# A change to a kernel

A Trainium2 kernel in Tile. Each change is traced through the code before it is run; then its result is given, and at the end why.

## The inputs

From the reference program:

~~~python
D_MODEL = 2048
BATCH = 1
SEQ = 256
DEPTH = 1
GRID_W = 64
CTX_LEN = 256
CONV_WIDTH = D_MODEL // 2
CONV_TAPS = 3
N_DIFF_HEADS = 8
DIFF_HEAD_DIM = 64
ATTN_WIDTH = N_DIFF_HEADS * 2 * DIFF_HEAD_DIM
ROPE_THETA = 10000.0
AXIS_ROT = DIFF_HEAD_DIM // 2
Q_BLOCK = 128
RMS_EPS = 1e-6
QK_SCALE = DIFF_HEAD_DIM ** -0.5
A_OFF = 0
Q_OFF = A_OFF + 4 * CONV_WIDTH
K_OFF = Q_OFF + ATTN_WIDTH
V_OFF = K_OFF + ATTN_WIDTH
ZB_OFF = V_OFF + ATTN_WIDTH
G_OFF = ZB_OFF + ATTN_WIDTH
PROJ_COLS = G_OFF + 2 * D_MODEL
kernel_name = "hybrid_shortconv_diffattn_dit_block"
_drawn_inputs = setup_inputs
def setup_inputs(seed: int = 0) -> dict:
    key = jax.random.key(seed)
    ks = jax.random.split(key, 14)
    f32 = jnp.float32
    x = jax.random.normal(ks[0], (BATCH, SEQ, D_MODEL), f32)
    c = jax.random.normal(ks[1], (BATCH, D_MODEL), f32)
    ctx = jax.random.normal(ks[2], (BATCH, CTX_LEN, D_MODEL), f32)
    c_ctx = jax.random.normal(ks[3], (D_MODEL,), f32)
    w_ada = jax.random.normal(ks[4], (DEPTH, D_MODEL, 3 * D_MODEL), f32) * (0.5 * D_MODEL ** -0.5)
    b_ada = jax.random.normal(ks[5], (DEPTH, 3 * D_MODEL), f32) * 0.01
    w_in = jax.random.normal(ks[6], (DEPTH, D_MODEL, PROJ_COLS), f32) * (D_MODEL ** -0.5)
    conv_w = jax.random.normal(ks[7], (DEPTH, CONV_TAPS, CONV_WIDTH), f32) * (CONV_TAPS ** -0.5)
    diff_lambda = jax.random.normal(ks[8], (DEPTH, 4, DIFF_HEAD_DIM), f32) * 0.1
    subln_w = 1.0 + 0.01 * jax.random.normal(ks[9], (DEPTH, 2 * DIFF_HEAD_DIM), f32)
    w_out_a = jax.random.normal(ks[10], (DEPTH, CONV_WIDTH, D_MODEL), f32) * (CONV_WIDTH ** -0.5)
    w_out_b = jax.random.normal(ks[11], (DEPTH, ATTN_WIDTH, D_MODEL), f32) * (ATTN_WIDTH ** -0.5)
    w_o = jax.random.normal(ks[12], (DEPTH, D_MODEL, D_MODEL), f32) * (D_MODEL ** -0.5)
    final_norm_w = 1.0 + 0.01 * jax.random.normal(ks[13], (D_MODEL,), f32)
    return {"x": x, "c": c, "ctx": ctx, "c_ctx": c_ctx, "w_ada": w_ada, "b_ada": b_ada,
            "w_in": w_in, "conv_w": conv_w, "diff_lambda": diff_lambda, "subln_w": subln_w,
            "w_out_a": w_out_a, "w_out_b": w_out_b, "w_o": w_o, "final_norm_w": final_norm_w}
def setup_inputs(seed=0):
    import zlib
    import numpy as np
    out = dict(_drawn_inputs(seed))
    spreads = {}
    factors = {'b_ada': 7.352, 'diff_lambda': 8.0, 'subln_w': 8.0, 'final_norm_w': 5.563}
    for name, (base, spread) in spreads.items():
        noise = np.random.default_rng([zlib.crc32(name.encode()), seed]).standard_normal(out[name].shape)
        drawn = base * np.exp(spread * noise) if base else spread * noise
        out[name] = __import__('jax').numpy.asarray(drawn.astype(out[name].dtype))
    for name, factor in factors.items():
        out[name] = (out[name] * factor).astype(out[name].dtype)
    return out
~~~

## The kernel

This version passes the check below.

~~~python
import math
from contextlib import ExitStack
import numpy as np
import concourse.bass as bass
import concourse.tile as tile
from concourse import mybir
from concourse._compat import with_exitstack
F32 = mybir.dt.float32
F32R = mybir.dt.float32r
BF16 = mybir.dt.bfloat16
AF = mybir.ActivationFunctionType
ALU = mybir.AluOpType
AX = mybir.AxisListType
P = 128
D = 2048
T = 256
KT = D // P
GROUPS = [(k, 1) for k in range(4)] + [(k, 2) for k in range(4, 16, 2)]
CONVW = 1024
NH = 8
HD = 64
A_XA, A_GB, A_GC, A_ZA = 0, 1024, 2048, 3072
Q_OFF, K_OFF, V_OFF, ZB_OFF, G_OFF = 4096, 5120, 6144, 7168, 8192
EPS = 1e-6
QK_SCALE = HD ** -0.5
LAM_INIT = 0.8 - 0.6 * math.exp(0.0)
C_ID, C_ONE, C_COS, C_SIN = 0, 128, 256, 512
C_ALL = 768
RAWB, ADAB, T1B = 6, 6, 3
AHEAD = 4
ATT0, ATTS = 4, 4
KEEP, LAG = 8, 3
WARM = 20
STAT = 2
GLAG = 4
SC = 3
FIRST = (0, 0, 5, 7)
def shape_constants():
    f = np.float32
    rows = T // 64
    row = np.repeat(np.arange(rows, dtype=f), 64)
    col = np.tile(np.arange(64, dtype=f), rows)
    inv = np.power(f(10000.0), -np.arange(0, 32, 2, dtype=f) / f(32)).astype(f)
    ar, ac = row[:, None] * inv, col[:, None] * inv
    ang = np.concatenate([ar, ar, ac, ac], axis=-1).astype(f)
    cos, sin = np.cos(ang).astype(f), np.sin(ang).astype(f)
    sign = np.where((np.arange(64) % 32) < 16, f(-1), f(1))
    k = np.zeros((P, C_ALL), f)
    k[:, C_COS:C_COS + T] = np.concatenate([cos.T, cos.T], 0)
    k[:, C_SIN:C_SIN + T] = np.concatenate([(sin * sign).T, (sin * sign).T], 0)
    k[:, C_ONE:C_ONE + P] = 1.0
    k[:, C_ID:C_ID + P] = np.eye(P, dtype=f)
    return k
@with_exitstack
def block_kernel(ctx: ExitStack, tc: tile.TileContext, x, c, cx, c_ctx, w_ada, b_ada, w_in, conv_w,
                 diff_lambda, subln_w, w_out_a, w_out_b, w_o, final_w, consts, out):
    nc = tc.nc
    V, A, G, E = nc.vector, nc.scalar, nc.gpsimd, nc.tensor
    one = ctx.enter_context(tc.tile_pool(name="one", bufs=1))
    wp = ctx.enter_context(tc.tile_pool(name="wp", bufs=4))
    sm = ctx.enter_context(tc.tile_pool(name="sm", bufs=2))
    early = ExitStack()
    p1 = early.enter_context(tc.tile_pool(name="p1", bufs=2))
    ps = ctx.enter_context(tc.tile_pool(name="ps", bufs=8, space=bass.MemoryType.PSUM))
    def bank(name):
        return ps.tile([P, 512], F32, tag="bank", name=name)
    specs, made = {}, {}
    def later(name, shape, tag, dtype=F32):
        specs[name] = (shape, dtype, tag)
        def get():
            if name not in made:
                made[name] = one.tile(shape, dtype, tag=tag, name=name)
            return made[name]
        return get
    plan = []
    def do(fn, *args):
        plan.append((None, lambda _, fn=fn, args=args: fn(*args)))
    def use(spec, fn):
        plan.append((spec, fn))
    def split(raw, hi, lo):
        A.copy(hi, raw)
        V.tensor_tensor(lo, raw, hi.bitcast(F32), op=ALU.subtract)
    def piece(w, k0, nk, c0, name, dst=None):
        return (w, k0, nk, c0, 512, name, True, dst)
    def rawpiece(w, k0, nk, c0, width, name, take=None):
        return (w, k0, nk, c0, width, name, False, take)
    room = {True: RAWB, False: ADAB}
    def run_plan():
        loads = [s for s, _ in plan if s is not None]
        kind = [s[6] or s[3] >= 2 * D for s in loads]
        queue = {t: [n for n in range(len(loads)) if kind[n] == t] for t in (True, False)}
        open_, raws, parts = {True: 0, False: 0}, {}, {}
        state = {"split": 0}
        def advance(done):
            while True:
                n = state["split"]
                if n in raws and n < done + AHEAD:
                    name, two, dst = loads[n][5:]
                    if two:
                        nk = loads[n][2]
                        hi, lo = dst() if dst else (wp.tile([P, nk, 512], F32R, tag="hi", name=f"hi_{name}"),
                                                    wp.tile([P, nk, 512], F32R, tag="lo", name=f"lo_{name}"))
                        split(raws.pop(n), hi, lo)
                        parts[n] = (hi, lo)
                        open_[True] -= 1
                    elif dst:
                        dst(raws.pop(n))
                        parts[n] = None
                        open_[kind[n]] -= 1
                    else:
                        parts[n] = raws.pop(n)
                    state["split"] += 1
                    continue
                ready = [q[0] for t, q in queue.items() if q and open_[t] < room[t]]
                if not ready:
                    return
                n = min(ready)
                w, k0, nk, c0, width, name = loads[n][:6]
                pool, tag = (wp, "raw") if kind[n] else (p1, "ada")
                raw = pool.tile([P, nk, width], F32, tag=tag, name=f"raw_{name}", bufs=RAWB if pool is wp else ADAB)
                nc.sync.dma_start(raw, w[k0 * P:(k0 + nk) * P, c0:c0 + width].rearrange("(k p) n -> p k n", p=P))
                raws[n] = raw
                queue[kind[n]].pop(0)
                open_[kind[n]] += 1
        n = 0
        for spec, fn in plan:
            if spec is None:
                fn(None)
            else:
                advance(n)
                fn(parts.pop(n))
                if not spec[6] and not spec[7]:
                    open_[kind[n]] -= 1
                n += 1
    cst = one.tile([P, C_COS], F32, name="cst")
    rot = one.tile([P, 2 * T], F32, tag="rot", name="rot")
    nc.scalar.dma_start(cst, consts[:, 0:C_COS])
    cosT, sinT = rot[:, 0:T], rot[:, T:2 * T]
    ones, ident = cst[:, C_ONE:C_ONE + P], cst[:, C_ID:C_ID + P]
    half = D // 2
    xins = {}
    def load_tokens(s, t):
        for n in range(2):
            if s == 0:
                if n == 0:
                    whole = one.tile([P, 2, half], F32, tag=f"vv{t}", name=f"xin{s}{t}")
                xin = whole[:, n]
            else:
                pool, tag, bufs = ((wp, "raw", RAWB), (wp, "raw", RAWB), (p1, "ada", ADAB), (p1, "hctx", 2))[t * 2 + n]
                xin = pool.tile([P, half], F32, tag=tag, name=f"xin{s}{t}{n}", bufs=bufs)
            nc.sync.dma_start(xin, (x, cx)[s][0, t * P:(t + 1) * P, n * half:(n + 1) * half])
            xins[s, t, n] = xin
    for t in range(2):
        load_tokens(0, t)
    H = one.tile([P, KT, 2, T], F32R, name="H")
    hc = {}
    NC, NV = 32, 73
    cv = one.tile([NC, P], F32, tag="kT0", name="cv")
    vec = one.tile([NV, P], F32, tag="kT1", name="vec")
    nc.scalar.dma_start(cv[0:16, :], c.rearrange("b (k p) -> (b k) p", p=P))
    nc.scalar.dma_start(cv[16:32, :], c_ctx.rearrange("(k p) -> k p", p=P))
    nc.scalar.dma_start(vec[0:48, :], b_ada.rearrange("b (k p) -> (b k) p", p=P))
    nc.scalar.dma_start(vec[48:72, :], conv_w.rearrange("b t (k p) -> (b t k) p", p=P))
    nc.scalar.dma_start(vec[72:73, :], subln_w)
    csg = one.tile([P, 32], F32, name="csg")
    nlam = one.tile([P, 1], F32, name="nlam")
    V.memset(nlam, 1.0)
    A.activation(csg[:, 0:1], nlam, AF.Sigmoid)
    ct = one.tile([P, NC], F32, name="ct")
    vt = one.tile([P, NV], F32, name="vt")
    bT, convT = vt[:, 0:48], vt[:, 48:72]
    subT = one.tile([P, 1], F32, name="subT")
    cT = one.tile([P, P], F32, name="cT")
    cond = cT[:, 0:2 * KT].rearrange("p (k s) -> p k s", s=2)
    G.memset(cT, 0.0)
    warm = bank("warm")
    for n in range(WARM):
        E.matmul(warm[:, 0:P], cT, cT, start=True, stop=True)
    def columns(dst, src, n):
        pt = bank("cols")
        E.transpose(pt[:, :n], src, ident[0:n, 0:n])
        V.tensor_copy(dst, pt[:, :n])
    def condition():
        columns(ct, cv, NC)
        A.activation(csg, ct, AF.Sigmoid)
        V.tensor_tensor(cond.rearrange("p k s -> p s k"), ct.rearrange("p (s k) -> p s k", s=2),
                        csg.rearrange("p (s k) -> p s k", s=2), op=ALU.mult)
        A.activation(nlam, csg[:, 0:1], AF.Sqrt)
    def vectors():
        columns(vt, vec, NV)
        V.tensor_scalar(subT, vt[:, 72:73], 1.0 - LAM_INIT, None, op0=ALU.mult)
    def load_late():
        nc.sync.dma_start(rot, consts[:, C_COS:C_ALL])
        dl = sm.tile([P, 4, HD], F32, tag="b2", name="dl")
        nc.sync.dma_start(dl, diff_lambda.rearrange("b f d -> b (f d)").broadcast_to([P, 4 * HD])
                          .rearrange("p (f d) -> p f d", d=HD))
        dl2 = dl.rearrange("p (a b) d -> p a b d", b=2)
        lam2 = sm.tile([P, 2], F32, tag="lam", name="lam2")
        V.tensor_tensor(dl2[:, :, 0, :], dl2[:, :, 0, :], dl2[:, :, 1, :], op=ALU.mult)
        V.tensor_reduce(lam2, dl2[:, :, 0, :], AX.X, ALU.add)
        A.activation(lam2, lam2, AF.Exp)
        V.tensor_tensor(nlam, lam2[:, 1:2], lam2[:, 0:1], op=ALU.subtract)
        V.tensor_scalar(nlam, nlam, -LAM_INIT, None, op0=ALU.add)
    def rstd_of(ssq, n, width, name, pool=sm):
        w = pool.tile([P, 4, width], F32, tag="rs", name=f"{name}_w")
        v, s, r, t = (w[:, i, :] for i in range(4))
        V.tensor_scalar(v, ssq, 1.0 / n, EPS, op0=ALU.mult, op1=ALU.add)
        A.activation(s, v, AF.Sqrt)
        V.reciprocal(r, s)
        V.tensor_tensor(t, r, r, op=ALU.mult)
        V.scalar_tensor_tensor(t, t, -0.5, v, op0=ALU.mult, op1=ALU.mult)
        V.scalar_tensor_tensor(r, t, 1.5, r, op0=ALU.add, op1=ALU.mult)
        return r
    XT = [one.tile([P, KT // 2, T], F32, tag=f"xt{n}", name=f"XT{n}") for n in range(4)]
    def xt(s, k, n):
        return XT[2 * s + k // 8][:, k % 8:k % 8 + n, :]
    def pair(name):
        return sm.tile([P, 2, T], F32, tag="t1", bufs=T1B, name=name)
    both_rows = pair("rstd")
    rows = [both_rows[:, s, :] for s in range(2)]
    stats = {}
    def transpose_tokens(s):
        ssq = sm.tile([P, 2, 2], F32, tag="ssq", name=f"ssq{s}")
        tot = sm.tile([P, 2], F32, tag="tot", name=f"tot{s}")
        for t in range(2):
            xin = [xins.pop((s, t, n)) for n in range(2)]
            junk = sm.tile([P, 2, half], BF16, tag="b4", name=f"junk{s}{t}")
            for n in range(2):
                V.scalar_tensor_tensor(junk[:, n], xin[n], 1.0, xin[n], op0=ALU.mult, op1=ALU.mult,
                                       accum_out=ssq[:, t, n:n + 1])
            for g in range(KT // 4):
                if (t, g) == (1, STAT):
                    V.tensor_tensor(tot, ssq[:, :, 0], ssq[:, :, 1], op=ALU.add)
                    r = rstd_of(tot, D, 2, f"r{s}")
                pt = bank(f"xt_{s}{t}{g}")
                for i in range(4):
                    E.transpose(pt[:, i * P:(i + 1) * P], xin[g // 2][:, (g % 2 * 4 + i) * P:(g % 2 * 4 + i + 1) * P],
                                ident)
                A.copy(xt(s, g * 4, 4)[:, :, t * P:(t + 1) * P], pt.rearrange("p (k q) -> p k q", q=P))
        diags = pair(f"diag{s}")
        diag = [diags[:, t, 0:P] for t in range(2)]
        for t in range(2):
            V.tensor_scalar(diag[t], ident, r[:, t:t + 1], None, op0=ALU.mult)
        stats[s] = diag
        if s:
            room.update({True: RAWB, False: ADAB})
    def spread_rows(s):
        pr = bank(f"rows{s}")
        for t in range(2):
            E.matmul(pr[:, t * P:(t + 1) * P], ones, stats[s][t], start=True, stop=True)
        A.copy(rows[s], pr[:, 0:T])
    def load_context():
        load_tokens(1, 0)
        load_tokens(1, 1)
    scT = one.tile([P, KT, 2], F32, name="scT")
    shT = one.tile([P, KT, 2], F32, name="shT")
    def ada_items(k0, nk, part):
        width = nk * P
        per = {1: 8, 2: 4, 3: 2, 4: 2}[nk]
        box = {}
        items = []
        def fn(kk):
            def f(raw):
                if kk == 0:
                    box["pa"] = bank(f"ada_{part}_{k0}")
                pa = box["pa"]
                for i in range(per):
                    k = kk + i
                    q = 32 * (k % 4)
                    E.matmul(pa[q:q + 32, 0:width], cT[:, 2 * k:2 * k + 32], raw[:, i, :], start=k < 4, stop=k >= KT - 4)
                if kk + per == KT:
                    box["row"] = sm.tile([P, width], F32, tag="b2", name=f"arow_{part}_{k0}")
                    A.copy(box["row"], pa[:, 0:width])
            return f
        def finish():
            row = box["row"]
            pt = bank(f"adat_{part}_{k0}")
            for i in range(nk):
                E.transpose(pt[:, i * P:(i + 1) * P], row[:, i * P:(i + 1) * P], ident)
            sums = sm.tile([P, nk, 2], F32, tag="adas", name=f"adas_{part}_{k0}")
            V.tensor_reduce(sums, pt[:, 0:width].rearrange("p (k j a) -> p k a j", j=4, a=32)[:, :, 0:2, :], AX.X, ALU.add)
            dst = (shT, scT)[part][:, k0:k0 + nk, :]
            b = bT[:, part * KT + k0:part * KT + k0 + nk].unsqueeze(2).broadcast_to([P, nk, 2])
            V.scalar_tensor_tensor(dst, sums, float(part), b, op0=ALU.add, op1=ALU.add)
        for kk in range(0, KT, per):
            items.append((rawpiece(w_ada[0], kk, per, part * D + k0 * P, width, f"ada{part}_{k0}_{kk}"), fn(kk)))
        return items, finish
    scaled = {}
    def modulate_scale(k0, nk, streams=(0, 1)):
        for s in streams:
            hf = scaled[k0, s] = sm.tile([P, nk, T], F32, tag="b4", name=f"hf{k0}{s}")
            for i in range(nk):
                V.scalar_tensor_tensor(hf[:, i, :], xt(s, k0 + i, 1)[:, 0, :], scT[:, k0 + i, s:s + 1], rows[s],
                                       op0=ALU.mult, op1=ALU.mult)
    def modulate_shift(k0, nk, streams=(0, 1)):
        for s in streams:
            hf, dst = scaled.pop((k0, s)), H[:, k0:k0 + nk]
            if s:
                dst = p1.tile([P, nk, 2, T], F32R, tag="hctx", name=f"hctx{k0}")
                hc.update({k0 + i: dst[:, i] for i in range(nk)})
            for i in range(nk):
                sh, hi, lo = shT[:, k0 + i, s:s + 1], dst[:, i, 0, :], dst[:, i, 1, :]
                A.activation(hi, hf[:, i, :], AF.Identity, bias=sh)
                V.scalar_tensor_tensor(lo, hf[:, i, :], sh, hi.bitcast(F32), op0=ALU.add, op1=ALU.subtract)
    kT = [later(f"kT{j}", [P, 4, 2, T], f"kT{j}") for j in range(2)]
    vv = [later(f"vv{j}", [P, 4, 512], f"vv{j}") for j in range(2)]
    def stream(s, k):
        return hc[k] if s else H[:, k]
    def cuts(k0, nk):
        return [(k, min(2, k0 + nk - k)) for k in range(k0, k0 + nk, 2)]
    def value_mms(pb, parts, i, b, k, first, last):
        hi, lo = parts
        ts = slice((b % 2) * P, (b % 2) * P + P)
        h = stream(b // 2, k)
        hh, hl = h[:, 0, ts], h[:, 1, ts]
        for n, (l, r) in enumerate(((hh, hi[:, i, :]), (hh, lo[:, i, :]), (hl, hi[:, i, :]))):
            E.matmul(pb, l, r, start=first and n == 0, stop=last and n == 2)
    def key_mms(pb, parts, i, ct, s, k, first, last):
        hi, lo = parts
        cs = slice(ct * P, (ct + 1) * P)
        h = stream(s, k)
        for n, (l, r) in enumerate(((hi, h[:, 0, :]), (hi, h[:, 1, :]), (lo, h[:, 0, :]))):
            E.matmul(pb[:, s * T:(s + 1) * T], l[:, i, cs], r, start=first and n == 0, stop=last and n == 2)
    def first_keys(parts, j, s):
        for ct in range(4):
            pb = bank(f"k_{j}{ct}{s}")
            key_mms(pb, parts, 0, ct, s, 0, True, True)
            A.copy(kT[j]()[:, ct, s, :], pb[:, s * T:(s + 1) * T])
    def first_values(parts, j, s):
        for b in (2 * s, 2 * s + 1):
            pb = bank(f"v_{j}{b}")
            value_mms(pb, parts, 0, b, 0, True, True)
            A.copy(vv[j]()[:, b, :], pb)
    def key_steps(k0, nk, j):
        box, held, last = {}, [], k0 + nk
        def step(kk, per, s, ct):
            parts = held[(kk - k0) // 2]
            if (s, kk) == (0, k0):
                box[ct] = bank(f"k{k0}_{j}{ct}")
            for i in range(per):
                key_mms(box[ct], parts, i, ct, s, kk + i, kk + i == k0, kk + i == last - 1)
            if s and kk + per == last:
                dst = kT[j]()[:, ct].rearrange("p s t -> p (s t)")
                V.tensor_tensor(dst, box[ct], dst, op=ALU.add)
        out = []
        for kk, per in cuts(k0, nk):
            out.append((piece(w_in[0], kk, per, K_OFF + j * 512, f"k{j}_{kk}"), held.append))
            out += [(None, lambda _, a=(kk, per, 0, ct): step(*a)) for ct in range(4)]
        for ct in range(4):
            out += [(None, lambda _, a=(kk, per, 1, ct): step(*a)) for kk, per in cuts(k0, nk)]
        return out
    def value_steps(k0, nk, j):
        box, held = {}, []
        def step(kk, per, b):
            if kk == k0:
                box[b] = bank(f"v{k0}_{j}{b}")
            for i in range(per):
                value_mms(box[b], held[-1], i, b, kk + i, kk + i == k0, kk + i == k0 + nk - 1)
            if kk + per == k0 + nk:
                dst = vv[j]()[:, b, :]
                V.tensor_tensor(dst, box[b], dst, op=ALU.add)
        out = []
        for kk, per in cuts(k0, nk):
            out.append((piece(w_in[0], kk, per, V_OFF + j * 512, f"v{j}_{kk}"), held.append))
            out += [(None, lambda _, a=(kk, per, b): step(*a)) for b in range(4)]
        return out
    def project_items(w, c0, nk, mov, evac, name):
        box = {}
        def fn(kk):
            def f(parts):
                hi, lo = parts
                for q in range(2):
                    if kk == 0:
                        box[q] = bank(f"{name}_{q}")
                    for c in range(2):
                        out, cs = box[q][:, c * T:(c + 1) * T], slice((2 * q + c) * P, (2 * q + c + 1) * P)
                        for i in range(2):
                            m = mov(kk + i)
                            for n, (l, r) in enumerate(((hi, m[:, 0, :]), (hi, m[:, 1, :]), (lo, m[:, 0, :]))):
                                E.matmul(out, l[:, i, cs], r, start=c + kk + i + n == 0,
                                         stop=c == 1 and kk + i == nk - 1 and n == 2)
                    if kk + 2 == nk:
                        evac(q, box[q].rearrange("p (c t) -> p c t", c=2))
            return f
        return [(piece(w, kk, 2, c0, f"{name}_{kk}"), fn(kk)) for kk in range(0, nk, 2)]
    def h_lat(k):
        return H[:, k]
    def rope(dst, t, name):
        n = t.shape[1]
        cos, sin = (r.unsqueeze(1).broadcast_to([P, n, T]) for r in (cosT, sinT))
        sh = pair(f"rope_{name}")[:, 0:n, :]
        V.stream_shuffle(sh, t, [i ^ 16 for i in range(32)])
        V.tensor_tensor(sh, sh, sin, op=ALU.mult)
        V.tensor_tensor(dst, t, cos, op=ALU.mult)
        V.tensor_tensor(dst, dst, sh, op=ALU.add)
    late = {}
    middle = ExitStack()
    def open_middle():
        late["pa"] = middle.enter_context(tc.tile_pool(name="pa", bufs=2))
        late["ossq"] = late["pa"].tile([P, 2 * NH], F32, tag="ossq", bufs=1, name="ossq")
        late["zs"] = late["pa"].tile([P, NH, T], F32, tag="zs", bufs=1, name="zs")
    def open_late():
        late["M"] = ctx.enter_context(tc.tile_pool(name="p2", bufs=1)).tile([P, KT, 2, T], F32R, name="M")
    room.update({True: RAWB - 2, False: ADAB - 1})
    do(condition)
    do(transpose_tokens, 0)
    do(vectors)
    (scale, scale_end), (shift, shift_end) = ada_items(*GROUPS[0], 1), ada_items(*GROUPS[0], 0)
    for n, it in enumerate(scale + shift):
        use(*it)
        if n == 0:
            do(load_context)
        if n == len(scale):
            do(spread_rows, 0)
            do(scale_end)
            do(modulate_scale, 0, 1, (0,))
    do(shift_end)
    do(modulate_shift, 0, 1, (0,))
    held = []
    for n, (off, j) in enumerate(((K_OFF, 0), (K_OFF, 1), (V_OFF, 0), (V_OFF, 1))):
        def first(parts, f=(first_keys, first_values)[n // 2], j=j):
            f(parts, j, 0)
            held.append((f, parts, j))
        use(piece(w_in[0], 0, 1, off + j * 512, f"first{n}"), first)
    do(transpose_tokens, 1)
    def first_context(n):
        f, parts, j = held[n]
        f(parts, j, 1)
    (scale, scale_end), (shift, shift_end) = ada_items(*GROUPS[1], 1), ada_items(*GROUPS[1], 0)
    steps = [(spread_rows, 1), (modulate_scale, 0, 1, (1,)), (modulate_shift, 0, 1, (1,))]
    steps += [(first_context, n) for n in range(4)]
    steps[SC:SC] = [(scale_end,), (modulate_scale, *GROUPS[1])]
    order = list(zip(FIRST, scale + shift))
    for n in range(len(steps) + 1):
        for at, it in order:
            if at == n:
                use(*it)
        if n < len(steps):
            do(*steps[n])
    do(shift_end)
    do(modulate_shift, *GROUPS[1])
    for n, g in enumerate(GROUPS[1:]):
        nxt, tails = [], {}
        if n + 2 < len(GROUPS):
            (scale, scale_end), (shift, shift_end) = ada_items(*GROUPS[n + 2], 1), ada_items(*GROUPS[n + 2], 0)
            nxt = scale + shift
        kv = key_steps(*g, 0) + key_steps(*g, 1) + value_steps(*g, 0) + value_steps(*g, 1)
        done, total = 0, len(nxt)
        for i, it in enumerate(kv):
            use(*it)
            for f in tails.pop(i, []):
                do(*f)
            while done < total and done * (len(kv) - KEEP) < total * (i + 1):
                use(*nxt[done])
                done += 1
                if done == len(scale):
                    tails[i + LAG] = [(scale_end,), (modulate_scale, *GROUPS[n + 2])]
                if done == total:
                    tails[i + LAG] = [(shift_end,), (modulate_shift, *GROUPS[n + 2])]
        assert not tails
    do(load_late)
    do(early.close)
    do(open_middle)
    def rope_k(h):
        kl = kT[h // 4]()[:, h % 4:h % 4 + 1, 0, :]
        rope(kl, kl, f"k{h}")
    qT = later("qT", [P, NH, T], "xt0")
    def q_evac(j):
        def f(q, pb):
            h = j * 4 + 2 * q
            rope(qT()[:, h:h + 2, :], pb, f"q{h}")
        return f
    for j in range(2):
        for n, it in enumerate(project_items(w_in[0], Q_OFF + j * 512, KT, h_lat, q_evac(j), f"q{j}")):
            use(*it)
            if j and n in (1, 4):
                do(rope_k if n == 1 else lambda h: split_head(h), 0)
    def osb(t):
        return qT().rearrange("p h (t e) -> p t h e", e=P)[:, t]
    att, parts_of = {}, {}
    def split_head(h):
        k, q = kT[h // 4]()[:, h % 4].rearrange("p s t -> p (s t)"), qT()[:, h, :]
        ks = late["pa"].tile([P, 2, 512], F32R, tag="ks", name=f"ks{h}")
        qh = late["pa"].tile([P, 2, T], F32R, tag="qh", name=f"qh{h}")
        ql = late["pa"].tile([P, T], F32R, tag="ql", name=f"ql{h}")
        halves = (slice(0, HD), slice(HD, P))
        for m in range(2):
            own, other = halves[m], halves[1 - m]
            A.copy(ks[own, m, :], k[own, :])
            V.tensor_tensor(ks[other, m, :], k[own, :], ks[own, m, :].bitcast(F32), op=ALU.subtract)
            A.copy(qh[own, m, :], q[own, :])
            A.copy(qh[other, m, :], q[own, :])
            V.tensor_tensor(ql[own, :], q[own, :], qh[own, m, :].bitcast(F32), op=ALU.subtract)
        parts_of[h] = ks, qh, ql
    def scores(h, t):
        n = f"{h}{t}"
        ks, qh, ql = parts_of[h]
        e = sm.tile([P, 2, 512], F32, tag="b4", name=f"e{n}")
        sums = late["pa"].tile([P, 2], F32, tag="sums", name=f"sums{n}")
        mx = late["pa"].tile([P, 2], F32, tag="mx", name=f"mx{n}")
        both = [bank(f"sc{n}{m}") for m in range(2)]
        for m in range(2):
            E.matmul(both[m], qh[:, m, t * P:(t + 1) * P], ks[:, m, :], start=True, stop=False)
        for m in range(2):
            rows = slice(m * HD, (m + 1) * HD)
            E.matmul(both[m], ql[rows, t * P:(t + 1) * P], ks[rows, m, :], start=False, stop=True)
        for m, sc in enumerate(both):
            V.tensor_reduce(mx[:, m:m + 1], sc, AX.X, ALU.max)
            V.tensor_scalar(mx[:, m:m + 1], mx[:, m:m + 1], -QK_SCALE, None, op0=ALU.mult)
            A.activation(e[:, m, :], sc, AF.Exp, bias=mx[:, m:m + 1], scale=QK_SCALE, accum_out=sums[:, m:m + 1])
        r = late["pa"].tile([P, 2], F32, tag="rr", name=f"rr{n}")
        V.reciprocal(r, sums)
        V.tensor_scalar(r[:, 1:2], r[:, 1:2], nlam, None, op0=ALU.mult)
        A.mul(e[:, 1, :], e[:, 1, :], r[:, 1:2])
        V.scalar_tensor_tensor(e[:, 0, :], e[:, 0, :], r[:, 0:1], e[:, 1, :], op0=ALU.mult, op1=ALU.add)
        att[h, t] = e
    def probs_t(h, t):
        n = f"{h}{t}"
        e = att[h, t]
        tp = bank(f"aT{n}")
        for kb in range(4):
            E.transpose(tp[:, kb * P:(kb + 1) * P], e[:, 0, kb * P:(kb + 1) * P], ident)
        aT = sm.tile([P, 4, P], F32, tag="b2", name=f"aT{n}")
        A.copy(aT, tp.rearrange("p (k q) -> p k q", q=P))
        att[h, t] = aT
    def mix(h, t):
        aT = att.pop((h, t))
        po = bank(f"o{h}{t}")
        for kb in range(4):
            E.matmul(po[:, 0:P], aT[:, kb, :], vv[h // 4]()[:, kb, (h % 4) * P:(h % 4 + 1) * P], start=kb == 0, stop=kb == 3)
        V.tensor_copy(osb(t)[:, h, :], po[:, 0:P])
        junk = late["pa"].tile([P, P], BF16, tag="ojunk", bufs=1, name=f"ojunk{h}{t}")
        A.activation(junk, po[:, 0:P], AF.Square, accum_out=late["ossq"][:, t * NH + h:t * NH + h + 1])
    U = [later(f"U{j}", [P, 4, 2, T], f"xt{2 + j}", F32R) for j in range(2)]
    ya_all = later("ya", [P, 8, T], "xt1")
    def conv_items(j):
        def ya(q):
            return ya_all()[:, j * 4 + 2 * q:j * 4 + 2 * q + 2, :]
        def xa(q, pb):
            A.copy(ya(q), pb)
        def gc(q, pb):
            u, y = pair(f"u{j}{q}"), ya(q)
            V.tensor_tensor(u, pb, y, op=ALU.mult)
            for c in range(2):
                w = [convT[:, tap * 8 + j * 4 + 2 * q + c:][:, 0:1] for tap in range(3)]
                V.tensor_scalar(y[:, c, :], u[:, c, :], w[1], None, op0=ALU.mult)
                for to, of, tap in ((slice(1, T), slice(0, T - 1), 0), (slice(0, T - 1), slice(1, T), 2)):
                    V.scalar_tensor_tensor(y[:, c, to], u[:, c, of], w[tap], y[:, c, to], op0=ALU.mult, op1=ALU.add)
        def gb(q, pb):
            V.tensor_tensor(ya(q), pb, ya(q), op=ALU.mult)
        def za(q, pb):
            sg = pair(f"zas{j}{q}")
            A.activation(sg, pb, AF.Sigmoid)
            V.tensor_tensor(sg, pb, sg, op=ALU.mult)
            V.tensor_tensor(ya(q), sg, ya(q), op=ALU.mult)
            split(ya(q), U[j]()[:, 2 * q:2 * q + 2, 0, :], U[j]()[:, 2 * q:2 * q + 2, 1, :])
        items = []
        for off, f, nm in ((A_XA, xa, "xa"), (A_GC, gc, "gc"), (A_GB, gb, "gb"), (A_ZA, za, "za")):
            items += project_items(w_in[0], off + j * 512, KT, h_lat, f, f"{nm}{j}")
        return items
    def zb_evac(j):
        def f(q, pb):
            h = j * 4 + 2 * q
            sg = pair(f"zbs{h}")
            A.activation(sg, pb, AF.Sigmoid)
            V.scalar_tensor_tensor(late["zs"][:, h:h + 2, :], pb, subT, sg, op0=ALU.mult, op1=ALU.mult)
        return f
    OB = [later(f"OB{j}", [P, 4, 2, T], f"kT{j}", F32R) for j in range(2)]
    def head_norm():
        r = rstd_of(late["ossq"], P, 2 * NH, "ro", late["pa"])
        for t in range(2):
            V.tensor_tensor(osb(t), osb(t), r[:, t * NH:(t + 1) * NH].unsqueeze(2).broadcast_to([P, NH, P]), op=ALU.mult)
    def head_out(h):
        tp = bank(f"oT{h}")
        for n in range(4):
            E.transpose(tp[:, n * P:(n + 1) * P], osb(n % 2)[:, h + n // 2, :], ident)
        g, ob = pair(f"og{h}"), OB[h // 4]()[:, h % 4:h % 4 + 2]
        V.tensor_tensor(g, tp.rearrange("p (c t) -> p c t", c=2), late["zs"][:, h:h + 2, :], op=ALU.mult)
        split(g, ob[:, :, 0, :], ob[:, :, 1, :])
    units = [(h, t) for h in range(NH) for t in range(2)]
    stages = {}
    for n, u in enumerate(units):
        for lag, f in ((0, scores), (4, probs_t), (5, mix)):
            stages.setdefault(ATT0 + ATTS * n + lag, []).insert(0, (f, u))
    for h in range(1, NH):
        stages.setdefault(ATT0 + ATTS * 2 * h - 4, []).append((rope_k, (h,)))
        stages.setdefault(ATT0 + ATTS * 2 * h - 2, []).append((split_head, (h,)))
    zb_items = [it for j in range(2) for it in project_items(w_in[0], ZB_OFF + j * 512, KT, h_lat, zb_evac(j), f"zb{j}")]
    for n, it in enumerate(zb_items + conv_items(0) + conv_items(1)):
        use(*it)
        for f, u in stages.pop(n, []):
            do(f, *u)
    assert not stages
    do(head_norm)
    gm = later("gm", [P, 8, T], "xt1")
    def merge_items(j):
        def gate(q, pb):
            A.activation(gm()[:, 2 * q:2 * q + 2, :], pb, AF.Sigmoid)
        def first(q, pb):
            V.tensor_tensor(gm()[:, 4 + 2 * q:6 + 2 * q, :], pb, gm()[:, 2 * q:2 * q + 2, :], op=ALU.mult)
        def second(q, pb):
            t, k, M = pair(f"z{j}{q}"), j * 4 + 2 * q, late["M"]
            V.tensor_tensor(t, pb, gm()[:, 2 * q:2 * q + 2, :], op=ALU.mult)
            V.tensor_tensor(t, t, gm()[:, 4 + 2 * q:6 + 2 * q, :], op=ALU.add)
            split(t, M[:, k:k + 2, 0, :], M[:, k:k + 2, 1, :])
        return (project_items(w_in[0], G_OFF + j * 512, KT, h_lat, gate, f"ga{j}")
                + project_items(w_out_a[0], j * 512, 8, lambda k: U[k // 4]()[:, k % 4], first, f"ya{j}")
                + project_items(w_in[0], G_OFF + D + j * 512, KT, h_lat, gate, f"gb{j}")
                + project_items(w_out_b[0], j * 512, 8, lambda k: OB[k // 4]()[:, k % 4], second, f"yb{j}"))
    gate_bc = later("gate_bc", [P, D], "vv0")
    gate_parts = later("gate_parts", [P, 2, 2, 512], "vv1", F32R)
    fw = later("fw", [P, D], "xt0")
    def load_rows():
        nc.sync.dma_start(gate_bc(), b_ada[:, 2 * D:3 * D].broadcast_to([P, D]))
        nc.sync.dma_start(fw(), final_w.unsqueeze(0).broadcast_to([P, D]))
    do(load_rows)
    def gate_items(j):
        box = {}
        def take(kk):
            def f(raw):
                if kk == 0:
                    box["acc"] = sm.tile([P, 512], F32, tag="b2", name=f"gacc{j}")
                acc = box["acc"]
                for i in range(2):
                    cs = cond[:, kk + i, 0:1]
                    if kk + i == 0:
                        V.tensor_scalar(acc, raw[:, i, :], cs, None, op0=ALU.mult)
                    else:
                        V.scalar_tensor_tensor(acc, raw[:, i, :], cs, acc, op0=ALU.mult, op1=ALU.add)
                if kk + 2 == KT:
                    split(acc, *(gate_parts()[:, j % 2, n, :] for n in range(2)))
            return f
        return [(rawpiece(w_ada[0], kk, 2, 2 * D + j * 512, 512, f"gate{j}_{kk}", take(kk)), lambda _: None)
                for kk in range(0, KT, 2)]
    def ones_r():
        late["ones"] = one.tile([P, P], F32R, tag="rot", name="ones_r")
        A.copy(late["ones"], ones)
    def gate_spread(j):
        pg = bank(f"gbc{j}")
        for n in range(2):
            E.matmul(pg, late["ones"], gate_parts()[:, j % 2, n, :], start=n == 0, stop=n == 1)
        gsl = gate_bc()[:, j * 512:(j + 1) * 512]
        V.tensor_tensor(gsl, pg, gsl, op=ALU.add)
    for j in range(4):
        gi = gate_items(j)
        for n, it in enumerate(merge_items(j)):
            use(*it)
            if j == 0 and n < NH and n % 2 == 0:
                do(head_out, n)
            if j == 0 and n == NH:
                do(middle.close)
                do(open_late)
                do(ones_r)
            if n == GLAG and j:
                do(gate_spread, j - 1)
            if n % 3 == 2:
                use(*gi.pop(0))
        assert not gi
    yo = [later(f"yo{t}", [P, D], ("xt1", "vv1")[t]) for t in range(2)]
    fss = [one.tile([P, 5], F32, name=f"fssq{t}") for t in range(2)]
    def load_residual(t):
        nc.sync.dma_start(yo[t](), x[0, t * P:(t + 1) * P, :])
    do(load_residual, 0)
    def out_mm(pb, t, k, hi, lo, i, c0=0, width=512):
        ts = slice(t * P, (t + 1) * P)
        hh, hl = late["M"][:, k, 0, ts], late["M"][:, k, 1, ts]
        for n, (l, r) in enumerate(((hh, hi), (hh, lo), (hl, hi))):
            E.matmul(pb[:, 0:width], l, r[:, i, c0:c0 + width], start=k == 0 and n == 0, stop=k == KT - 1 and n == 2)
    def out_evac(pb, c0, width, t, slot):
        cs = slice(c0, c0 + width)
        y = yo[t]()[:, cs]
        g = sm.tile([P, width], F32, tag="b2", name=f"fg{slot}{t}")
        V.tensor_tensor(g, pb[:, 0:width], gate_bc()[:, cs], op=ALU.mult)
        V.tensor_tensor(y, y, g, op=ALU.add)
        if width < 512:
            V.scalar_tensor_tensor(g, y, 1.0, y, op0=ALU.mult, op1=ALU.mult, accum_out=fss[t][:, slot:slot + 1])
            G.tensor_tensor(y, y, fw()[:, cs], op=ALU.mult)
        else:
            A.activation(g, y, AF.Square, accum_out=fss[t][:, slot:slot + 1])
            V.tensor_tensor(y, y, fw()[:, cs], op=ALU.mult)
    def out_items(j):
        box = {}
        def fn(kk):
            def f(parts):
                hi, lo = parts
                for t in range(2):
                    if kk == 0:
                        box[t] = bank(f"f{j}{t}")
                    for i in range(2):
                        out_mm(box[t], t, kk + i, hi, lo, i)
                    if kk + 2 == KT:
                        out_evac(box[t], j * 512, 512, t, j)
            return f
        return [(piece(w_o[0], kk, 2, j * 512, f"o{j}_{kk}"), fn(kk)) for kk in range(0, KT, 2)]
    def finish(t, count):
        tot = sm.tile([P, 1], F32, tag="tot", name=f"ftot{t}")
        V.tensor_reduce(tot, fss[t][:, 0:count], AX.X, ALU.add)
        r = rstd_of(tot, D, 1, f"rf{t}")
        for n, (c0, c1) in enumerate(((0, D // 2), (D // 2, D))):
            y = yo[t]()[:, c0:c1]
            if n:
                A.mul(y, y, r)
            else:
                V.tensor_scalar(y, y, r, None, op0=ALU.mult)
            (nc.sync, nc.scalar)[n].dma_start(out[0, t * P:(t + 1) * P, c0:c1], y)
    def last_items(j):
        hi_all = H.rearrange("p k a t -> p k (a t)")
        held, box = [], {}
        def fn(kk):
            def f(parts):
                held.append((kk, parts))
                if kk == 0:
                    box[0] = bank(f"f{j}0")
                for i in range(2):
                    out_mm(box[0], 0, kk + i, *parts, i)
                if kk + 2 == KT:
                    out_evac(box[0], j * 512, 512, 0, j)
                    for n in range(2):
                        pb = bank(f"f{j}1{n}")
                        for k2, p2 in held:
                            for i in range(2):
                                out_mm(pb, 1, k2 + i, *p2, i, n * 256, 256)
                        if n == 0:
                            finish(0, 4)
                        out_evac(pb, j * 512 + n * 256, 256, 1, j + n)
                    finish(1, 5)
            return f
        return [(piece(w_o[0], kk, 2, j * 512, f"o{j}_{kk}",
                       lambda kk=kk: (hi_all[:, kk:kk + 2, :],
                                      (U + OB)[kk // 4]().rearrange("p k a t -> p k (a t)")[:, kk % 4:kk % 4 + 2, :])),
                 fn(kk))
                for kk in range(0, KT, 2)]
    for j in range(3):
        for n, it in enumerate(out_items(j)):
            use(*it)
            if (j, n) == (0, GLAG):
                do(gate_spread, 3)
                do(load_residual, 1)
    for it in last_items(3):
        use(*it)
    run_plan()
_INS = ['x', 'c', 'ctx', 'c_ctx', 'w_ada', 'b_ada', 'w_in', 'conv_w', 'diff_lambda', 'subln_w',
        'w_out_a', 'w_out_b', 'w_o', 'final_norm_w']
def kernel(**inputs):
    import concourse.bacc as _bacc
    from concourse.bass_utils import run_bass_kernel_spmd as _run
    nc = _bacc.Bacc("TRN2", target_bir_lowering=False, num_devices=1)
    arrays, args = {}, []
    given = {n: np.ascontiguousarray(inputs[n]) for n in _INS} | {"consts": shape_constants()}
    for name, a in given.items():
        arrays[f"in_{name}_dram"] = a
        args.append(nc.dram_tensor(f"in_{name}_dram", a.shape, mybir.dt.from_np(a.dtype), kind="ExternalInput").ap())
    args.append(nc.dram_tensor("out_0_dram", (1, T, D), F32, kind="ExternalOutput").ap())
    with tile.TileContext(nc) as tc:
        block_kernel(tc, *args)
    r = _run(nc, [arrays], core_ids=[0])
    return r.results[0]["out_0_dram"]
~~~

## The check

Each version is built for the chip and then run in the instruction-level simulator with its race detector on. The run must end, and the outputs must be finite and agree with the reference within bounds. A version can fail by a data race, a semaphore race, a deadlock, NaN or inf, wrong values, a read of memory that it has not written, or a refusal by the build. The simulator fills memory that was never written with NaN and refuses most reads of bytes that still belong to an earlier tile. Tile gives a tile its slot at its first write; tiles of one tag take their slots in the order in which the code first writes them, while other ready work may be reordered; a deadlock over slots is found when the kernel is built.

## Change 1, to the kernel above

~~~diff
--- before.py
+++ after.py
@@ -60,6 +60,9 @@
     wp = ctx.enter_context(tc.tile_pool(name="wp", bufs=4))
     sm = ctx.enter_context(tc.tile_pool(name="sm", bufs=2))
     early = ExitStack()
+    kept = ExitStack()
+    kept.enter_context(tc.manual_schedule(engines={mybir.EngineType.DVE, mybir.EngineType.Activation,
+                                                   mybir.EngineType.PE, mybir.EngineType.SP}))
     p1 = early.enter_context(tc.tile_pool(name="p1", bufs=2))
     ps = ctx.enter_context(tc.tile_pool(name="ps", bufs=8, space=bass.MemoryType.PSUM))
     def bank(name):
@@ -85,6 +88,9 @@
     def rawpiece(w, k0, nk, c0, width, name, take=None):
         return (w, k0, nk, c0, width, name, False, take)
     room = {True: RAWB, False: ADAB}
+    lead = {"split": 1, "held": 0}
+    def set_lead(n):
+        lead["split"] = n
     def run_plan():
         loads = [s for s, _ in plan if s is not None]
         kind = [s[6] or s[3] >= 2 * D for s in loads]
@@ -94,8 +100,8 @@
         def advance(done):
             while True:
                 n = state["split"]
-                if n in raws and n < done + AHEAD:
-                    name, two, dst = loads[n][5:]
+                name, two, dst = loads[n][5:] if n < len(loads) else (None, False, None)
+                if n in raws and n < done + (lead["split"] - lead["held"] if two or dst else AHEAD):
                     if two:
                         nk = loads[n][2]
                         hi, lo = dst() if dst else (wp.tile([P, nk, 512], F32R, tag="hi", name=f"hi_{name}"),
@@ -176,6 +182,10 @@
     warm = bank("warm")
     for n in range(WARM):
         E.matmul(warm[:, 0:P], cT, cT, start=True, stop=True)
+    def fill(n):
+        pb = bank("fill")
+        for _ in range(n):
+            E.matmul(pb[:, 0:P], cT, cT, start=True, stop=True)
     def columns(dst, src, n):
         pt = bank("cols")
         E.transpose(pt[:, :n], src, ident[0:n, 0:n])
@@ -406,8 +416,10 @@
     do(transpose_tokens, 0)
     do(vectors)
     (scale, scale_end), (shift, shift_end) = ada_items(*GROUPS[0], 1), ada_items(*GROUPS[0], 0)
+    do(fill, 4)
     for n, it in enumerate(scale + shift):
         use(*it)
+        do(fill, (4, 4, 2, 2)[n])
         if n == 0:
             do(load_context)
         if n == len(scale):
@@ -415,17 +427,22 @@
             do(scale_end)
             do(modulate_scale, 0, 1, (0,))
     do(shift_end)
+    do(fill, 6)
     do(modulate_shift, 0, 1, (0,))
+    do(set_lead, AHEAD)
     held = []
     for n, (off, j) in enumerate(((K_OFF, 0), (K_OFF, 1), (V_OFF, 0), (V_OFF, 1))):
         def first(parts, f=(first_keys, first_values)[n // 2], j=j):
             f(parts, j, 0)
             held.append((f, parts, j))
+            lead["held"] += 1
         use(piece(w_in[0], 0, 1, off + j * 512, f"first{n}"), first)
     do(transpose_tokens, 1)
+    do(fill, 3)
     def first_context(n):
         f, parts, j = held[n]
         f(parts, j, 1)
+        lead["held"] -= 1
     (scale, scale_end), (shift, shift_end) = ada_items(*GROUPS[1], 1), ada_items(*GROUPS[1], 0)
     steps = [(spread_rows, 1), (modulate_scale, 0, 1, (1,)), (modulate_shift, 0, 1, (1,))]
     steps += [(first_context, n) for n in range(4)]
@@ -451,13 +468,15 @@
             for f in tails.pop(i, []):
                 do(*f)
             while done < total and done * (len(kv) - KEEP) < total * (i + 1):
-                use(*nxt[done])
-                done += 1
+                for _ in range(2):
+                    use(*nxt[done])
+                    done += 1
                 if done == len(scale):
                     tails[i + LAG] = [(scale_end,), (modulate_scale, *GROUPS[n + 2])]
                 if done == total:
                     tails[i + LAG] = [(shift_end,), (modulate_shift, *GROUPS[n + 2])]
         assert not tails
+    do(kept.close)
     do(load_late)
     do(early.close)
     do(open_middle)
~~~

### Trace

1. The diff in order.
 - `kept.enter_context(tc.manual_schedule(engines={DVE, Activation, PE, SP}))`: fixes the instruction order of four engines until `do(kept.close)`. No bytes are touched.
 - `lead`, `set_lead`: Python state only.
 - `advance`: the split limit becomes `lead["split"] - lead["held"]` for pieces with `two` or `dst`, and `AHEAD` for the others. It governs tags `hi` and `lo` (4 slots each).
 - `fill(n)`: one tile of tag `bank` and n matmuls on `cT`.
 - `do(fill, ...)` at several places, `do(set_lead, AHEAD)`, and `held` counted up in `first` and down in `first_context`.
 - The `nxt` loop now takes ada items two at a time.
 - `do(kept.close)` before `load_late`.

2. What the fixed order requires. Is there a cycle? With four engines in code order, each data dependency points backwards in that order. The only forward edge possible is a slot: a tile whose first write precedes the last use of every tile holding its tag's slots. GpSimd's only early work is `G.memset(cT, 0.0)`, which waits for nothing. The task therefore reduces to counting live tiles per tag in code order. The internals of `manual_schedule` are not printed; the reading here is that the named engines keep code order.

3. Does the new `advance` always split the current piece? `parts.pop(n)` needs n split at `done = n`. Call the indices f..f+3 for the four `first` pieces and d..d+3 for the ada items of GROUPS[1], with d = f+4.
 - At the initial lead of 1, ada pieces use `AHEAD`, so they are never held back. A `two` piece satisfies n < done + 1 only at its own turn.
 - `set_lead(AHEAD)` runs before f. At f: limit f+4, so f..f+3 split. At f+1 held is 1 and the limit is f+1+3 = f+4; at f+3 it is f+3+1. No piece is starved.
 - With held = 4 the limit is done + 0, which would starve a `two` piece. Are any used then? The pieces between the last `first` and the return of held are d..d+3, all ada (`two` False, `dst` None). Closed.
 - At `n == len(loads)` the guarded tuple `(None, False, None)` is used and n is not in `raws`, so `loads[n]` is not indexed.

4. `hi`/`lo`, 4 slots each, around the held pieces. `FIRST = (0, 0, 5, 7)` and `steps` after the insertion at 3 is: spread, scale, shift, scale_end, scale G1, then contexts 0, 1, 2, 3 at 5..8. Item d+2 comes before context 0, with held 4: limit d+2, so piece d+4 is not split and 4 tiles stay live. Item d+3 comes at 7, after contexts 0 and 1, with held 2: limit d+5, so d+4 is split, and 2 + 1 = 3 tiles are live. Had the limit stayed at `AHEAD`, d+4 would have wanted a fifth slot while 4 were held; the subtraction of `lead["held"]` closes it.

5. `hi`/`lo` in the key/value loop. `cuts` yields a single cut for nk 1 or 2, so each step list has one piece, whose tile is read until its last step. Steps with spec None do not call `advance`. At a kv piece p, p..p+3 may be split, and the preceding piece has no steps left: 4 live. At an ada item interleaved as `done = p+1` or p+2, the window is done..done+3, of which `done` itself is ada: at most 3 ahead plus p, 4 live. It fits exactly, with the two-at-a-time loop as well.

6. Does taking two ada items skip a trigger or overrun? `per` is 8 for nk 1 and 4 for nk 2, so `len(scale)` is 2 or 4 and the total 4 or 8, all even. `len(kv)` = 9+9+5+5 = 28, less KEEP gives 20.
 - Total 4: i=0 gives done 2, tail at 3; 40 < 4(i+1) at i=10 gives done 4, tail at 13.
 - Total 8: done 2 at i=0, 4 at i=5 (tail 8), 6 at i=10, 8 at i=15 (tail 18).
 The keys are distinct, below 28 and popped later, so `assert not tails` holds. The equality tests are all hit.

7. PSUM, 8 slots. `key_steps` opens 4 banks at s=0 and frees each at its s=1 add; the next list's first banks come after those. An ada bank `pa` may be open, and `finish` adds `adat`: 6 at most. `value_steps` and `first_*` free each bank at once. In the opening, `fill` has one bank beside `pa` and a transient `cols`, `rows` or transpose bank. Is `fill` harmful between accumulating ada matmuls? Its bank is its own tile, so its `start=True` cannot clear `pa`'s bits: the Trainium skill's PSUM page confines that clear to the one bank containing the output. Nothing reads its result.

8. `fill` operands: `cT` is [128,128] F32, zeroed by `G.memset` and partly written in `condition` before the first `fill`; output `pb[:, 0:P]` takes 512 bytes of a bank. These are the forms `warm` uses, with all bytes written. Repeated name "fill" shares tag "bank". `(4, 4, 2, 2)[n]` has n up to 3, since 2 + 2 items exist.

9. `raw` (6) and `ada` (6). A DMA is issued only when `open_[t] < room[t]`, and `open_` falls after the reading code has been emitted, so the SP order depends on earlier readers. `load_context` needs two `raw` slots and one `ada`: room is 4 and 5 until `transpose_tokens(1)` restores it, after those tiles are read. Totals are 6 and 6. SP's strict order adds no forward wait.

10. `hctx` (2): the context input, then hctx0, hctx1. The input is read in `transpose_tokens(1)` before hctx0 is written. hctx2 comes in the GROUPS[1] loop, after contexts 0..3 finished with hctx0; each later one follows the end of the group two back. Closed.

11. `b4` (2): the `junk` tiles are transient; `hf` for both streams is live from `modulate_scale` to `modulate_shift`, and no junk or other `hf` lies between (stream 1's first pair ends at step 2, G1's scale is step 4). `b2` (2): one `arow` from the last item of a part to its `finish`; scale ends at i=3 or 8, before shift's row at 10 or 15. `t1` (3): diag0, rstd, diag1. All fit.

12. One-slot tags: `vv0/vv1` hold the stream 0 inputs, last read in `transpose_tokens(0)`, before `first_values` writes them; `kT0/kT1` hold `cv`, `vec`, read in `columns` before `first_keys`. `rot` is written only in `load_late`, after the close.

13. `kept.close` runs while `p1` and `ps`, entered later, remain open. Nothing printed ties those pools to it; `early.close` follows two calls later. What the builder does with this crossing is not shown.

14. Weighing. Arithmetic is unchanged apart from unread fill matmuls, and reordering keeps tracked dependencies, so no race or wrong value follows. The riskiest access is the write of a `hi`/`lo` tile while the four `first` pieces are held under fixed order; `lead["split"] - lead["held"]` keeps it within four slots. The tightest count elsewhere is exactly four. No slot cycle was found; a pass is forecast, with the unseen scheduling call as the remaining doubt.

Verdict before the run: it passes the check (chance of passing: 88 in 100).

### Result

The version passed the check. It also gave the right result on a Trainium2 chip.

## Why change 1 passed

A near version deadlocked:

~~~text
DeadlockException: Deadlock detected!
Tile hi_k0_1_465 (needed by I-467, InstTensorCopy from kernel.py::81) is waiting for a slot of tag 'hi' of pool 'wp' (bufs=4); all of that tag's slots are held by hi_first0_240, hi_first1_258, hi_first2_286, hi_first3_311.
Tile raw_v0_2_471 (needed by I-472, InstDMACopy from kernel.py::121) is waiting for a slot of tag 'raw' of pool 'wp' (bufs=6); all of that tag's slots are held by raw_k0_1_246, raw_k0_2_452, raw_k1_1_264, raw_k1_2_454, raw_v0_1_292, raw_v1_1_317.
[cut]
~~~

From that version to this one (the hunks that bear on the fault; 4 others are left out):

~~~diff
--- before.py
+++ after.py
@@ -55,5 +55,5 @@
 def block_kernel(ctx: ExitStack, tc: tile.TileContext, x, c, cx, c_ctx, w_ada, b_ada, w_in, conv_w,
                  diff_lambda, subln_w, w_out_a, w_out_b, w_o, final_w, consts, out):
-    nc = tc.nc; ctx.enter_context(tc.manual_schedule(engines={mybir.EngineType.DVE}))
+    nc = tc.nc
     V, A, G, E = nc.vector, nc.scalar, nc.gpsimd, nc.tensor
     one = ctx.enter_context(tc.tile_pool(name="one", bufs=1))
@@ -61,4 +61,7 @@
     sm = ctx.enter_context(tc.tile_pool(name="sm", bufs=2))
     early = ExitStack()
+    kept = ExitStack()
+    kept.enter_context(tc.manual_schedule(engines={mybir.EngineType.DVE, mybir.EngineType.Activation,
+                                                   mybir.EngineType.PE, mybir.EngineType.SP}))
     p1 = early.enter_context(tc.tile_pool(name="p1", bufs=2))
     ps = ctx.enter_context(tc.tile_pool(name="ps", bufs=8, space=bass.MemoryType.PSUM))
@@ -86,4 +89,7 @@
         return (w, k0, nk, c0, width, name, False, take)
     room = {True: RAWB, False: ADAB}
+    lead = {"split": 1, "held": 0}
+    def set_lead(n):
+        lead["split"] = n
     def run_plan():
         loads = [s for s, _ in plan if s is not None]
@@ -95,6 +101,6 @@
             while True:
                 n = state["split"]
-                if n in raws and n < done + AHEAD:
-                    name, two, dst = loads[n][5:]
+                name, two, dst = loads[n][5:] if n < len(loads) else (None, False, None)
+                if n in raws and n < done + (lead["split"] - lead["held"] if two or dst else AHEAD):
                     if two:
                         nk = loads[n][2]
@@ -416,5 +428,7 @@
             do(modulate_scale, 0, 1, (0,))
     do(shift_end)
+    do(fill, 6)
     do(modulate_shift, 0, 1, (0,))
+    do(set_lead, AHEAD)
     held = []
     for n, (off, j) in enumerate(((K_OFF, 0), (K_OFF, 1), (V_OFF, 0), (V_OFF, 1))):
@@ -422,9 +436,12 @@
             f(parts, j, 0)
             held.append((f, parts, j))
+            lead["held"] += 1
         use(piece(w_in[0], 0, 1, off + j * 512, f"first{n}"), first)
     do(transpose_tokens, 1)
+    do(fill, 3)
     def first_context(n):
         f, parts, j = held[n]
         f(parts, j, 1)
+        lead["held"] -= 1
     (scale, scale_end), (shift, shift_end) = ada_items(*GROUPS[1], 1), ada_items(*GROUPS[1], 0)
     steps = [(spread_rows, 1), (modulate_scale, 0, 1, (1,)), (modulate_shift, 0, 1, (1,))]
~~~

The likeliest break was the `hi`/`lo` slots (4 each) while the four `first` pieces stay live for `first_context`. Call the ada items of `GROUPS[1]` d to d+3; d+4 is the piece `k0_1`.

In the near version the test is `n < done + AHEAD`, so `advance(d+1)` emits the split of d+4. `FIRST = (0, 0, 5, 7)` puts d+1 before `(spread_rows, 1)` and the context steps. The message shows the result: `hi_k0_1_465`, needed by an `InstTensorCopy` (likely `A.copy(hi, raw)`), waits while `hi_first0_240` to `hi_first3_311` hold every slot.

That version fixes only the DVE order. Likely its subtract in `split` then stood ahead of the DVE work of `modulate_scale` and `modulate_shift` for stream 1, which the contexts need before releasing a slot; the message does not name that pair. The starting kernel has the same `AHEAD` test but no fixed order, so that DVE work could go first.

Here `lead["split"] - lead["held"]` is 4 - 4 = 0 from the end of the fourth `first` piece until a context runs. At d+3 two contexts are done, the limit is d+5, and two held plus one new tile make three. The deciding rule, in fixed order no first write may stand ahead, on its own engine, of work that the freeing of its slot needs, comes from the code and the message.

The trace in hindsight. Step 5 listed too few ada positions: by step 6's own count a total of 8 puts pairs at i=0 and 5 after the key piece at i=0, and at i=10 and 15 after the one at i=9, so `done` goes up to p+4, not p+2; its bound of four live tiles still holds, since `done` itself is ada in each case. Step 4 decided it: it named d+4, the tile in the near version's message, as the fifth under `AHEAD`; the subtraction of `lead["held"]` holds that split back, and `lead["held"] -= 1` lets it go once contexts have run. Recounted: `len(kv)` is 28, the tails are 3 and 13 or 8 and 18, and the limit at d+3 is d+5. Steps 2 and 13 rested on unprinted scheduling internals; the result settles that the fixed order and the crossing close of `kept` build and run, on the chip too.

To carry over. When a change fixes engine order over a prefetching loop, count at each prefetch the tiles of the tag still held for later reads, and check that no first write precedes the work that must free its slot.
